# A change to a kernel

A Trainium2 kernel in Tile. Each change is traced through the code before it is run; then its result is given, and at the end why.

## The inputs

From the reference program:

~~~python
D_MODEL = 1024
BATCH = 1
SEQ = 256
DEPTH = 2
CHUNK = 64
Q_BLOCK = 128
D_MIX = D_MODEL
LRU_WIDTH = D_MIX // 2
LRU_BLOCKS = 8
LRU_BLOCK_W = LRU_WIDTH // LRU_BLOCKS
CONV_W = 4
RG_C = 8.0
ATTN_WIDTH = D_MIX - LRU_WIDTH
DIFF_HEADS = 4
DIFF_VDIM = ATTN_WIDTH // DIFF_HEADS
DIFF_DH = DIFF_VDIM // 2
ROPE_THETA = 10000.0
D_IN = 2 * LRU_WIDTH + 3 * ATTN_WIDTH
D_FF = 3 * D_MODEL
N_EXPERTS = 8
TOP_K = 2
N_DENSE = (DEPTH + 1) // 2
N_MOE = DEPTH // 2
EPS = 1e-6
MAX_OFFSET_CHUNKS = 64
kernel_name = 'hybrid_rglru_diffattn_moe_adaln'
~~~

The reference program's inputs, by name, type and shape:

~~~text
x: float32 [1, 256, 1024]
c: float32 [1, 1024]
positions: int32 [1, 256]
ada_w: float32 [2, 1024, 6144]
ada_b: float32 [2, 6144]
ln1_g: float32 [2, 1024]
ln2_g: float32 [2, 1024]
w_in: float32 [2, 1024, 2560]
conv_w: float32 [2, 4, 512]
conv_b: float32 [2, 512]
gate_a_w: float32 [2, 8, 64, 64]
gate_a_b: float32 [2, 512]
gate_x_w: float32 [2, 8, 64, 64]
gate_x_b: float32 [2, 512]
lru_lambda: float32 [2, 512]
lam_q1: float32 [2, 64]
lam_k1: float32 [2, 64]
lam_q2: float32 [2, 64]
lam_k2: float32 [2, 64]
subln_g: float32 [2, 128]
w_out: float32 [2, 1024, 1024]
ffn_w_gate: float32 [1, 1024, 3072]
ffn_w_up: float32 [1, 1024, 3072]
ffn_w_down: float32 [1, 3072, 1024]
moe_router: float32 [1, 1024, 8]
moe_w_gate: float32 [1, 8, 1024, 3072]
moe_w_up: float32 [1, 8, 1024, 3072]
moe_w_down: float32 [1, 8, 3072, 1024]
final_g: float32 [1024]
~~~

## The kernel

This version passes the check below. Parts that the changes do not touch are left out, as marked.

~~~python
import math
from contextlib import ExitStack
import numpy as np
import concourse.bass as bass
import concourse.tile as tile
from concourse import mybir
F32 = mybir.dt.float32
F32R = mybir.dt.float32r
I32 = mybir.dt.int32
U32 = mybir.dt.uint32
AF = mybir.ActivationFunctionType
ALU = mybir.AluOpType
AX = mybir.AxisListType
PSUM = bass.MemoryType.PSUM
P = 128
D = 1024
S = 256
NT = S // P
NK = D // P
L = 2
H = 4
NE = 8
DFF = 3072
NU = DFF // 512
EPS = 1e-6
SCALE = 64 ** -0.5
LINIT = [0.8 - 0.6 * math.exp(-0.3 * l) for l in range(L)]
RAW_BUFS = 10
RAW = 2048
PIECE = 1024
SPLIT_BUFS = 4
AHEAD = 3
# ... lines 33 to 38 stand in the diff
WARM = {"start": [0, 1, 3], "ffn": [1, 4, 7], "mix": [3, 3, 1], "logits": [0, 0], "rank": [3, 2]}
GATE2 = 11
ORDER = 'cst x a posc a inv par w a a w a a pos w a lam a w'
QPOS = 0
# ... lines 43 to 54 stand in the diff
        self.ctx, self.tc, self.nc, self.a = ctx, tc, tc.nc, a
        ctx.enter_context(tc.manual_schedule())
        self.const = ctx.enter_context(tc.tile_pool(name="const", bufs=1))
        self.core = ctx.enter_context(tc.tile_pool(name="core", bufs=1))
        self.rawp = ctx.enter_context(tc.tile_pool(name="rawp", bufs=RAW_BUFS))
        self.whp = ctx.enter_context(tc.tile_pool(name="whp", bufs=SPLIT_BUFS))
# ... lines 61 to 66 stand in the diff
        self.limit = self.first = 1 << 30
# ... lines 68 to 74 stand in the diff
        return t
    def fetch(self):
        i, e = next((i, e) for i, e in enumerate(self.stream) if e[1] is None)
        i -= self.first
# ... lines 79 to 90 stand in the diff
        self.spos += 1
        if self.stream[c][1] is None:
            self.fetch()
        raw = self.stream[c][1][h // PIECE]
        wh = self.whp.tile([P, PIECE], F32R, tag="wh", name="wh")
        wl = self.wlp.tile([P, PIECE], F32R, tag="wl", name="wl")
        nc.scalar.activation(wh, raw, AF.Copy)
        self.rests.append(lambda: nc.vector.tensor_tensor(wl, raw, wh.bitcast(F32), op=ALU.subtract))
        self.ready.append((wh, wl))
        if whole:
            self.split_rest()
    def split_rest(self):
        if self.rests:
            self.rests.pop(0)()
    def quarter(self, n):
        self.tick()
        self.refill()
        return self.piece(n)
# ... lines 109 to 115 stand in the diff
            ps = self.psum.tile([P, P], F32, tag="warm", name="warm")
        for _ in range(n):
            self.nc.tensor.matmul(ps, lhsT=self.ones, rhs=self.ones, start=True, stop=True)
    def after(self, n, fn):
        self.later.append([n, fn])
    def tick(self):
        for e in self.later:
            e[0] -= 1
        due = [e for e in self.later if e[0] <= 0]
        self.later = [e for e in self.later if e[0] > 0]
        for e in due:
            e[1]()
    def flush(self):
        while self.later:
            self.tick()
    def mm3(self, out, xh, xl, wh, wl, start, stop, w_stationary=False):
        mm = self.nc.tensor.matmul
        if w_stationary:
            mm(out, lhsT=wh, rhs=xh, start=start, stop=False)
            mm(out, lhsT=wh, rhs=xl, start=False, stop=False)
            mm(out, lhsT=wl, rhs=xh, start=False, stop=stop)
        else:
            mm(out, lhsT=xh, rhs=wh, start=start, stop=False)
            mm(out, lhsT=xh, rhs=wl, start=False, stop=False)
            mm(out, lhsT=xl, rhs=wh, start=False, stop=stop)
    def setup(self):
        nc, a, const = self.nc, self.a, self.const
        cst = const.tile([P, C_N], F32, name="cst")
# ... lines 144 to 147 left out
        work = self.work
# ... lines 149 to 157 left out
        posc = posc.bitcast(I32)
        dma = nc.sync.dma_start
        dma(ccol, a["ccol"])
        self.ones = const.tile([P, P], F32, name="ones")
        nc.gpsimd.memset(self.ones, 1.0)
        self.csil = const.tile([P, NK], F32, name="csil")
        nc.scalar.activation(self.csil, ccol, AF.Silu)
        first = [a["ada"][0, 0, q, h] for q in range(4) for h in range(2)]
        self.ahead = []
        for what in ORDER.split():
            if what == "a":
                self.ahead.append(self.load(first[len(self.ahead)]))
            elif what == "w":
                self.fetch()
            else:
                dma({"x": self.x, "cst": cst, "par": par, "pos": pos, "lam": lam, "posc": posc, "inv": inv}[what], a[what])
        self.rows = [self.mod_row(0, 0), None, None]
        self.ident = cst[:, C_ID:C_ID + P]
# ... lines 176 to 181 stand in the diff
        for t in range(NT):
            nc.vector.tensor_scalar(ang[:, t * 32:t * 32 + 32], inv, posf[:, t:t + 1], None, op0=ALU.mult)
        magic = 12582912.0
        self.sincos = self.pre.tile([P, 2, NT * 32], F32, name="sincos")
        for i in range(2):
            nc.vector.tensor_scalar(turn, ang, 1.0 / (2 * math.pi), 0.25 * i, op0=ALU.mult, op1=ALU.add)
            nc.vector.tensor_scalar(turn, turn, magic, None, op0=ALU.add)
            nc.vector.tensor_scalar(turn, turn, magic, None, op0=ALU.subtract)
            c1 = 6.28125
            c2 = float(np.float32(round((2 * math.pi - c1) * 2 ** 20) / 2 ** 20))
            c3 = 2 * math.pi - c1 - c2
            nc.vector.scalar_tensor_tensor(red, turn, -c1, ang, op0=ALU.mult, op1=ALU.add)
            nc.vector.scalar_tensor_tensor(red, turn, -c2, red, op0=ALU.mult, op1=ALU.add)
            nc.vector.scalar_tensor_tensor(red, turn, -c3, red, op0=ALU.mult, op1=ALU.add)
            if i:
                nc.vector.tensor_scalar(red, red, math.pi / 2, None, op0=ALU.add)
# ... lines 198 to 210 left out
        nc.vector.tensor_reduce(dots, pr, axis=AX.X, op=ALU.add)
# ... lines 212 to 216 left out
        nc.scalar.activation(u, ab, AF.Exp, scale=-1.0)
# ... lines 218 to 250 left out
        ps = self.psum.tile([P, 512], F32, tag="ada", name="adaps")
# ... lines 252 to 257 left out
        nc.vector.tensor_tensor(row, ps, row, op=ALU.add)
# ... lines 259 to 261 left out
        ps = self.psum.tile([P, 256], F32, tag=bank, name="adaps")
# ... lines 263 to 272 left out
    def ada_sums(self, l, g, half, acc):
        nc = self.nc
        for i in range(NK if half is None else 4):
            raw = self.load(self.a["ada"][l, g, i // 2 + (0 if half is None else 2 * half), i % 2])
            for j in range(2):
                src = raw[:, j * 1024:(j + 1) * 1024]
# ... lines 279 to 281 left out
    def ada_bias(self, l, g, half, n, tag):
        acc = self.work.tile([P, 4 * n], F32, tag=tag, name="sums")
        self.nc.gpsimd.memset(acc, 0.0)
        cols = slice(0, n) if half is None else slice(half * n, half * n + n)
# ... lines 286 to 289 left out
        ps = self.psum.tile([P, n], F32, tag=bank, name="adaps")
# ... lines 291 to 312 left out
        cp = self.psum.tile([P, 4], F32, tag="tr", name="colps")
# ... lines 314 to 322 left out
        cp = self.psum.tile([P, 2, 4], F32, tag="tr", name="colps")
# ... lines 324 to 333 left out
    def mod_cols(self, row, w, name):
        nc = self.nc
        cp = self.psum.tile([P, 4, 4], F32, tag="tr", name="colps")
        for q in range(4):
            nc.tensor.matmul(cp[:, q, :], lhsT=row[:, q * P:(q + 1) * P], rhs=self.sel, start=True, stop=True)
        cols = self.small.tile([P, 2, 4], F32, tag=name, name=name, bufs=1)
# ... lines 340 to 343 left out
        cp = self.psum.tile([P, 2, 4], F32, tag="tr", name="colps")
        for q in range(2):
            nc.tensor.matmul(cp[:, q, :], lhsT=self.rows[2][:, q * P:(q + 1) * P], rhs=self.sel, start=True, stop=True)
        g = self.small.tile([P, 4, 2], F32, tag="gain2", name="gain2", bufs=1)
        lng = self.par[:, l, Q_LN2:Q_LN2 + NK].rearrange("p (j q) -> p j q", j=4)
        nc.vector.scalar_tensor_tensor(g, cp.rearrange("p q j -> p j q"), 1.0, lng, op0=ALU.add, op1=ALU.mult)
        self.gain2 = g.rearrange("p j q -> p (j q)")
    def second_gate(self, banks="row"):
        nc = self.nc
        self.g2 = self.const.tile([P, D], F32, tag="g2", name="g2")
# ... lines 354 to 371 left out
        nc.vector.tensor_scalar(k, v.bitcast(I32), 1, None, op0=ALU.arith_shift_right)
# ... lines 373 to 375 left out
        for _ in range(3):
# ... lines 377 to 381 left out
    def sumsq(self, t, n):
        if n == 0:
            self.ss[t] = self.small.tile([P, 2], F32, tag=f"ss{t}", name="ss")
        junk = self.work.tile([P, 512], F32, tag=self.junk, name="junk", bufs=2)
        self.nc.scalar.activation(junk, self.x[:, t, n * 512:(n + 1) * 512], AF.Square,
                                  accum_out=self.ss[t][:, n:n + 1])
# ... lines 388 to 416 left out
        return self.core.tile([P, D], F32, tag="xn", name=name, bufs=2)
    def flip(self, banks, xn, t, b0):
        for n, ps in enumerate(banks):
            for i in range(2):
                b = b0 + 2 * n + i
                self.nc.tensor.transpose(ps[:, i, t * P:(t + 1) * P], xn[:, b * P:(b + 1) * P], self.ident)
# ... lines 423 to 426 left out
    def modulate(self, hh, hl, b, ps, gain, shift, one=False):
# ... lines 428 to 435 left out
    def cut(self, hi, lo, src, act=False):
        nc = self.nc
        if act:
            nc.scalar.activation(hi, src, AF.Copy)
        else:
            nc.vector.tensor_copy(hi, src)
        nc.vector.tensor_tensor(lo, src, hi.bitcast(F32), op=ALU.subtract)
# ... lines 443 to 457 left out
        wh, wl = self.quarter(2)
        mm = self.nc.tensor.matmul
        tiles = [slice(t * P, (t + 1) * P) for t in range(NT)]
# ... lines 461 to 485 left out
    def rows_by_token(self, ps, xh, xl, first, done, ahead=2):
# ... lines 487 to 509 left out
        tp = self.psum.tile([P, H, P], F32, tag="tr", name="qkT")
# ... lines 511 to 530 left out
    def lru_gates(self, l, which):
# ... lines 532 to 536 left out
        for g in range(2):
# ... lines 538 to 542 left out
            for m in range(2):
                i = 2 * g + m
                nc.scalar.activation(gt[:, i, :], ps[:, m, :], AF.Sigmoid,
                                     bias=self.par[:, l, qb + i:qb + i + 1])
# ... lines 547 to 563 left out
        nc.scalar.activation(self.th, self.th, AF.Sqrt, scale=-1.0)
# ... lines 565 to 570 left out
        for ps in yps:
# ... lines 572 to 579 left out
    def softmax(self, l, qr, kr, hp, t):
        nc = self.nc
        s = self.work.tile([P, 2, 2, S], F32, tag="sm", name="sm", bufs=3)
        ps = [self.psum.tile([P, 2, S], F32, tag="s", name="sps") for _ in range(2)]
        for g in range(2):
            for c in range(2):
                rows = slice(64 * c, 64 * c + 64)
# ... lines 587 to 592 left out
        nc.vector.tensor_reduce(mx, s, axis=AX.X, op=ALU.max, negate=True)
# ... lines 594 to 610 left out
        tp = self.psum.tile([P, 2, NT, P], F32, tag="tr", name="pT")
# ... lines 612 to 633 left out
    def heads_T(self, l, t, o, hi, lo):
        nc = self.nc
        ts = slice(t * P, (t + 1) * P)
        tp = self.psum.tile([P, H, P], F32, tag=("tr", "o0")[t], name="oT")
# ... lines 638 to 642 left out
    def add_to_x(self, t, n, ps, grow):
        nc = self.nc
        ns = slice(n * 512, (n + 1) * 512)
        tmp = self.work.tile([P, 512], F32, tag="rt", name="res", bufs=2)
# ... lines 647 to 649 left out
    def glu_T(self, xh, xl):
        nc = self.nc
        hh = self.work.tile([P, 4, S], F32R, tag="fh", name="fh", bufs=2)
        hl = self.work.tile([P, 4, S], F32R, tag="fl", name="fl", bufs=2)
        sg = [self.work.tile([P, 2, S], F32, tag="sg", name="sg", bufs=2) for _ in range(2)]
# ... lines 655 to 670 left out
    def glu_unit(self, u, nt, xh, xl):
        nc = self.nc
        hh = self.work.tile([P, 4, nt * P], F32R, tag="fh", name="fh", bufs=2)
        hl = self.work.tile([P, 4, nt * P], F32R, tag="fl", name="fl", bufs=2)
        sg = [self.work.tile([P, 512], F32, tag="sg", name="sg", bufs=2) for t in range(nt)]
        gate = [self.psum.tile([P, 512], F32, tag="gu", name="gps") for _ in range(nt)]
        self.columns(gate, xh, xl)
        def act():
            for t in range(nt):
                nc.scalar.activation(sg[t], gate[t], AF.Silu)
        self.after(SILU, act)
        up = [self.psum.tile([P, 512], F32, tag="gu", name="ups") for _ in range(nt)]
        self.columns(up, xh, xl)
        def mul():
            for t in range(nt):
                nc.vector.tensor_tensor(sg[t], sg[t], up[t], op=ALU.mult)
        def flip(t):
            tp = self.psum.tile([P, 4, P], F32, tag="tr", name="hT")
            for b in range(4):
                nc.tensor.transpose(tp[:, b, :], sg[t][:, b * P:(b + 1) * P], self.ident)
            self.after(1, lambda: self.cut(hh[:, :, t * P:(t + 1) * P], hl[:, :, t * P:(t + 1) * P], tp, act=True))
        self.after(MUL0 if u == 0 else MUL, mul)
        for t in range(nt):
            self.after((FLIP0 if u == 0 else FLIP) + t, lambda t=t: flip(t))
# ... lines 695 to 700 stand in the diff
            if i < NU:
                order += [g[i], u[i]]
            if i > 0:
                order.append(d[i - 1])
        for ap in order:
            self.want(ap)
    def mix_start(self, l, xn, setup=None):
        nc = self.nc
        if l == 0:
            for t in range(NT):
                for n in range(2):
                    self.sumsq(t, n)
            for t, y in enumerate(self.inv_rms(*range(NT))):
                xn.append(self.normed(t, y))
        run = lambda steps, n=9: [next(steps, None) for _ in range(n)]
        hh, hl = self.halves("hh"), self.halves("hl")
        zk, zq = [[self.psum.tile([P, 512], F32, tag="z", name="zps") for _ in range(NT)] for _ in range(2)]
        z = self.z = [zq, zk]
        if l == 0:
            steps = self.ada_quarters(self.rows[0])
        banks = {}
        def flip(half, t):
            if t == 0:
                banks[half] = self.flip_banks(2, "hm")
            self.flip(banks[half], xn[t], t, 4 * half)
# ... lines 726 to 780 left out
    def layer_mix(self, l, xn, setup=None):
        nc, after, T = self.nc, self.after, TICKS[l]
# ... lines 783 to 795 left out
        def soft(t, hp):
            steps = self.softmax(l, got["q"], got["k"], hp, t)
# ... lines 798 to 825 left out
        if l == 0:
            first = self.ada(l, 1, self.rows[1])
# ... lines 828 to 850 left out
        ps = [[self.psum.tile([P, 512], F32, tag="wo", name="wops") for _ in range(2)] for _ in range(NT)]
# ... lines 852 to 862 left out
        self.shift2 = self.mod_cols(self.rows[1], 1, "shift2")
# ... lines 864 to 879 left out
    def mix_end(self, l, out):
        gate = self.ada_half(l, 2, 1, self.rows[2], "ada")
# ... lines 882 to 887 left out
    def dense(self, l, out):
        nc = self.nc
        banks, y, gate = self.mix_end(l, out)
        for _ in range(2):
# ... lines 892 to 907 left out
        ps = [[self.psum.tile([P, 512], F32, tag="acc", name="dps") for _ in range(2)] for _ in range(NT)]
        hT = None
# ... lines 910 to 916 left out
        for u in range(NU):
            new = self.glu_T(hh, hl)
            if hT is not None:
                self.down_unit(u - 1, ps, hT)
            hT = new
        self.flush()
        self.rows = [self.pre.tile([P, 512], F32, tag=f"row{g}", name=f"row{g}") for g in range(2)]
# ... lines 924 to 933 left out
    def route(self, out):
        nc, small = self.nc, self.small
        xh = [self.core.tile([P, D], F32R, tag=f"hh{t}", name="xh") for t in range(NT)]
        xl = [self.core.tile([P, D], F32R, tag=f"hl{t}", name="xl") for t in range(NT)]
# ... lines 938 to 969 left out
        for _ in range(HI):
            self.split_next(False)
        best(0)
        nc.vector.tensor_tensor(xl[0], out[0], xh[0].bitcast(F32), op=ALU.subtract)
        best(1)
        self.warm(WARM["rank"][0])
        gate = self.const.tile([P, NT, NE], F32, tag="gates", name="gates")
        mem = self.const.tile([P, NT, NE], F32, tag="member", name="member")
# ... lines 978 to 983 left out
        def gates():
            nc.scalar.activation(e, e, AF.Exp)
            sm = small.tile([P, NT, 1], F32, tag="tops", name="tops")
            nc.vector.tensor_tensor(sm, e[:, :, 0:1], e[:, :, 1:2], op=ALU.add)
            nc.vector.reciprocal(sm, sm)
            nc.vector.tensor_tensor(e, e, sm.to_broadcast([P, NT, 2]), op=ALU.mult)
            nc.vector.tensor_tensor(m, m, e[:, :, :, None].to_broadcast([P, NT, 2, NE]), op=ALU.mult)
            nc.vector.tensor_tensor(gate, m[:, :, 0, :], m[:, :, 1, :], op=ALU.add)
        self.after(4, gates)
        nc.vector.tensor_tensor(xl[1], out[1], xh[1].bitcast(F32), op=ALU.subtract)
        e = small.tile([P, NT, 2], F32, tag="tope", name="tope")
        nc.vector.tensor_tensor(e, top[:, :, 0:2], top[:, :, 0:1].to_broadcast([P, NT, 2]), op=ALU.subtract)
        rk = self.psum.tile([P, NT, NE], F32, tag="rk", name="rk")
        nc.tensor.matmul(rk[:, 0, :], lhsT=self.tri, rhs=mem[:, 0, :], start=True, stop=True)
        nc.tensor.matmul(rk[:, 1, :], lhsT=self.ones, rhs=mem[:, 0, :], start=True, stop=False)
        nc.tensor.matmul(rk[:, 1, :], lhsT=self.tri, rhs=mem[:, 1, :], start=False, stop=True)
        self.warm(WARM["rank"][1])
        self.after(1, lambda: gate2(1))
# ... lines 1002 to 1063 stand in the diff
        parts = []
        for n in range(2):
            ns = slice(n * 512, (n + 1) * 512)
            if last and n == 1:
                yf = work.tile([P, 512], F32, tag="sg", name="yf", bufs=2)
            else:
                yf = self.core.tile([P, 512], F32, tag="row2", name="yf")
            nc.vector.tensor_tensor(yf, y[n], self.g2[:, ns], op=ALU.mult)
            yield
            if last and n == 1:
                parts.append([yf])
                continue
            yy = self.core.tile([P, 2, 512], F32R, tag="xn", name="yy", bufs=2)
            yh, yl = yy[:, 0, :], yy[:, 1, :]
            nc.scalar.activation(yh, yf, AF.Copy)
            yield
            nc.vector.tensor_tensor(yl, yf, yh.bitcast(F32), op=ALU.subtract)
            parts.append((yh, yl))
            yield
        for n in range(2):
            ns = slice(n * 512, (n + 1) * 512)
            for t in range(NT):
                ps = self.psum.tile([P, 512], F32, tag="sc4" if last else "sc", name="scps")
                for i, part in enumerate(parts[n]):
                    p = pt[:, t, :]
                    nc.tensor.matmul(ps, lhsT=p if len(parts[n]) == 2 else p.bitcast(F32), rhs=part, start=(i == 0),
                                     stop=(i == len(parts[n]) - 1))
                yield
                nc.vector.scalar_tensor_tensor(self.x[:, t, ns], ps, gate[:, t, e:e + 1], self.x[:, t, ns],
                                               op0=ALU.mult, op1=ALU.add)
                if last:
                    self.sumsq(t, n)
    def spread(self, ticks, steps):
        ticks = list(ticks)
        def fn():
            n = 0
            while n == 0:
                try:
                    next(steps)
                except StopIteration:
                    return
                n = ticks.pop(0) if len(ticks) > 1 else ticks[0]
            self.after(n, fn)
        self.after(ticks.pop(0), fn)
    def experts(self, out):
# ... lines 1109 to 1170 stand in the diff
            ps = self.psum.tile([P, 4, P], F32, tag="sc", name="gaps2")
            for i in range(4):
                bs = slice((b + i) * P, (b + i + 1) * P)
                for n, (src, t) in enumerate(((xh, 0), (xl, 0), (xh, 1), (xl, 1))):
                    nc.tensor.matmul(ps[:, i, :], lhsT=src[t][:, bs], rhs=pl[:, t, :], start=(n == 0),
                                     stop=(n == 3))
            for i in range(4):
                nc.scalar.activation(ef[:, b + i, :], ps[:, i, :], AF.Identity,
                                     scale=self.gain2[:, b + i:b + i + 1], bias=self.shift2[:, b + i:b + i + 1])
        y = [self.psum.tile([P, 512], F32, tag="ye", name="yps2") for _ in range(2)]
        for u in range(NU):
            pss = []
            for w in ("mg", "mu"):
                raw = [self.load(a[w][e, u, h]).rearrange("p (k c) -> p k c", k=4) for h in range(2)]
                ps = self.psum.tile([P, 512], F32, tag="gu", name="gups2")
                for k in range(NK):
                    nc.tensor.matmul(ps, lhsT=ef[:, k, :], rhs=raw[k // 4][:, k % 4, :], start=(k == 0), stop=(k == NK - 1))
                pss.append(ps)
            s = work.tile([P, 512], F32, tag="sg", name="sg2", bufs=2)
            nc.scalar.activation(s, pss[0], AF.Silu)
            nc.vector.tensor_tensor(s, s, pss[1], op=ALU.mult)
            tp = self.psum.tile([P, 4, P], F32, tag="tr", name="hT2")
            for b in range(4):
                nc.tensor.transpose(tp[:, b, :], s[:, b * P:(b + 1) * P], self.ident)
            hT = work.tile([P, 4, P], F32, tag="fh", name="fh2", bufs=2)
            nc.scalar.activation(hT, tp, AF.Copy)
            raw = [self.load(a["md"][e, u, h]).rearrange("p (b n) -> p b n", b=4) for h in range(2)]
            for n in range(2):
                for b in range(4):
                    nc.tensor.matmul(y[n], lhsT=hT[:, b, :], rhs=raw[n][:, b, :],
                                     start=(u == 0 and b == 0), stop=(u == NU - 1 and b == 3))
        for _ in self.scatter(e, y, pt, gate):
            pass
    def final_gain(self):
        nc = self.nc
        self.fg = self.work.tile([P, D], F32, tag="eh", name="fg", bufs=3)
        row = self.core.tile([P, 512], F32, tag="row2", name="frow")
# ... lines 1208 to 1210 left out
    def final(self):
        nc = self.nc
        o = [[self.work.tile([P, 512], F32, tag=("fh", "fl")[n], name="o", bufs=2) for n in range(2)] for _ in range(NT)]
        for t, n in ((0, 0), (1, 0), (0, 1)):
            ns = slice(n * 512, (n + 1) * 512)
            nc.gpsimd.tensor_tensor(o[t][n], self.x[:, t, ns], self.fg[:, ns], op=ALU.mult)
        for t in range(NT):
            r, = self.inv_rms(t)
            for n in range(2):
                ns = slice(n * 512, (n + 1) * 512)
                if (t, n) == (1, 1):
                    nc.vector.scalar_tensor_tensor(o[t][n], self.x[:, t, ns], r, self.fg[:, ns], op0=ALU.mult,
                                                   op1=ALU.mult)
                else:
                    nc.scalar.activation(o[t][n], o[t][n], AF.Copy, scale=r)
                nc.sync.dma_start(self.a["out"][:, t, ns], o[t][n])
    def build(self):
        a, tc = self.a, self.tc
        for l in range(L):
            for c in range(5):
                self.want(a["win"][l, c])
            for c in (0, 1):
                self.want(a["wout"][l, c])
            if l == 0:
# ... lines 1235 to 1242 stand in the diff
                                   v=[3, 4], o0=[1], o1=[2], wo=[5, 3, 6, 4], row=[1, 2], row1=[2, 1], h=[3, 1, 5, 2],
                                   lps=[6, 4], rk=[6], gT=[6, 7, 5, 0], acc=[3, 4, 1, 2], sums=[5], gu=[0, 5, 6], ye=[1, 2],
                                   sc=[3, 4], sc4=[3, 4, 0, 5]))
        self.ss = {}
        with pool(name="pre", bufs=1) as self.pre:
            for l in range(L):
                with pool(name="mix", bufs=1) as self.work:
                    setup = None
                    if l == 0:
                        xn = []
                        setup = self.setup()
                        next(setup)
                    if l == 0:
                        self.rows[1] = self.mod_row(l, 1)
# ... lines 1257 to 1264 left out
        self.tiles = tiles
# ... lines 1266 to 1272 left out
        self.pool, self.uses, self.at = pool, uses, {u: 0 for u in uses}
# ... lines 1274 to 1276 left out
    def tile(self, shape, dtype, tag, name):
        banks = self.uses[tag]
        b = banks[self.at[tag] % len(banks)]
        self.at[tag] += 1
        n = int(np.prod(shape[1:]))
        t = self.pool.tile([P, 512], dtype, tag=f"bank{b}", name=name, bufs=1)[:, :n]
        if len(shape) == 3:
            t = t.rearrange("p (a b) -> p a b", a=shape[1])
        if len(shape) == 4:
            t = t.rearrange("p (a b c) -> p a b c", a=shape[1], b=shape[2])
        return t
def layout(i):
# ... lines 1289 to 1305 left out
    cols = [1024 + np.arange(1024), np.arange(512), 512 + np.arange(512), 2048 + np.arange(512)]
# ... lines 1307 to 1315 left out
    rows = lambda w: f(np.moveaxis(w.reshape(w.shape[:-2] + (w.shape[-2] // 512, 4, P, 2, 512)), (-3, -2), (-4, -3))).reshape(
# ... lines 1317 to 1345 left out
    gw = np.zeros((L, P, 8, P), np.float32)
    for w, n in enumerate(("gate_a_w", "gate_x_w")):
        g = f(i[n])
        for t in range(4):
            for s in range(2):
                gw[:, s * 64:(s + 1) * 64, w * 4 + t, s * 64:(s + 1) * 64] = g[:, 2 * t + s]
    r["gw"] = gw
    cst = np.zeros((P, C_N), np.float32)
    cst[:, C_ID:C_ID + P] = np.eye(P)
    cst[:, C_TRI:C_TRI + P] = np.triu(np.ones((P, P)), 1)
# ... lines 1356 to 1361 stand in the diff
def kernel(**inputs):
    import concourse.bacc as bacc
    from concourse.bass_utils import run_bass_kernel_spmd
    arrays = layout(inputs)
    nc = bacc.Bacc("TRN2", target_bir_lowering=False, num_devices=1)
    aps = {n: nc.dram_tensor("i_" + n, v.shape, mybir.dt.from_np(v.dtype), kind="ExternalInput").ap()
           for n, v in arrays.items()}
    aps["out"] = nc.dram_tensor("o_out", (P, NT, D), F32, kind="ExternalOutput").ap()
    with tile.TileContext(nc) as tc, ExitStack() as ctx:
        Kernel(ctx, tc, aps).build()
    r = run_bass_kernel_spmd(nc, [{"i_" + n: v for n, v in arrays.items()}], core_ids=[0])
    o = np.asarray(r.results[0]["o_out"])
    return np.ascontiguousarray(o.transpose(1, 0, 2)).reshape(1, S, D)
~~~

## The check

Each version is built for the chip and then run in the instruction-level simulator with its race detector on. The run must end, and the outputs must be finite and agree with the reference within bounds. A version can fail by a data race, a semaphore race, a deadlock, NaN or inf, wrong values, a read of memory that it has not written, or a refusal by the build. The simulator fills memory that was never written with NaN and refuses most reads of bytes that still belong to an earlier tile. Tile gives a tile its slot at its first write; tiles of one tag take their slots in the order in which the code first writes them, while other ready work may be reordered; a deadlock over slots is found when the kernel is built.

## Change 1, to the kernel above

~~~diff
--- before.py
+++ after.py
@@ -33,6 +33,11 @@
 FIRST = [1, 9, 8]
 GATHER = [18, 7, 10]
 SCATTER = [1, 1, 1, 6, 1, 1, 5, 2, 2, 2, 2]
+SCATTER_S = [1, 1, 1, 2, 2, 2, 2]
+PLACES = [0, 5, 1, 2, 6, 3, 4, 7]
+LONG = 5
+BIG = [p < LONG for p in PLACES]
+HALF = P // 2
 HI = 4
 MORE = [0, 0, 0]
 START1 = [1, 0, 1]
@@ -43,12 +48,12 @@
 ONE = 4
 START0 = [0, 2, 0, 2, 0, 2, 0, 0, 0]
 ADA1 = [5, 1, 2]
-SHORT = 48
+SHORT = 12
 FLIP, FLIP0, SILU, MUL, MUL0 = 3, 5, 3, 1, 2
 BOTH = 0
 TICKS = [{"setup": [3, 4, 5, 5, 6, 11], "steps": [1, 1, 1, 4], "rk": [9, 10], "rq": [10, 10], "tk": [10, 11], "tq": [12, 12], "s": [12, 14, 16, 17], "conv": [13, 13], "gate": [14, 14], "decay": 15, "scan": 16, "gelu": 17, "out": [19, 19], "v": 22, "att": [22, 22], "norm": [22, 27], "ada": [12, 12, 12, 15, 15, 16, 19, 19, 20], "fill": [0, 4, 4]}, {"setup": [1, 3, 3, 7, 7, 8, 10], "steps": [1, 1, 1, 4], "rk": [9, 9], "rq": [10, 11], "tk": [10, 10], "tq": [11, 12], "s": [12, 14, 16, 17], "conv": [11, 13], "gate": [14, 14], "decay": 15, "scan": 16, "gelu": 17, "out": [19, 21], "v": 21, "att": [22, 24], "norm": [23, 31], "ada": [7, 9, 10, 10, 15, 15, 16, 17, 18], "fill": [1, 1, 3]}]
-C_ID, C_TRI, C_IOTA, C_SEL = 0, 128, 256, 384
-C_N = 388
+C_ID, C_TRI, C_IOTA, C_SEL, C_TIE, C_PLACE = 0, 128, 256, 384, 388, 396
+C_N = 404
 Q_LN1, Q_LN2, Q_CW, Q_CB, Q_BA, Q_BX, Q_LAM, Q_SUB, Q_N = 0, 8, 16, 32, 36, 40, 44, 48, 49
 class Kernel:
     def __init__(self, ctx, tc, a):
@@ -61,6 +66,7 @@
         self.wlp = ctx.enter_context(tc.tile_pool(name="wlp", bufs=SPLIT_BUFS))
         self.small = ctx.enter_context(tc.tile_pool(name="small", bufs=2))
         self.stream = []
+        self.whole = set()
         self.spos = 0
         self.ready = []
         self.rests = []
@@ -68,7 +74,9 @@
         self.later = []
         self.dbg = {}
     def want(self, ap):
-        self.stream += [[ap[h], None] for h in range(2)]
+        self.stream += [[(lambda h=h: ap[h]), None] for h in range(2)]
+    def split_at(self, i):
+        return i < len(self.stream) and i not in self.whole
     def load(self, ap, pool=None, tag="raw", bufs=RAW_BUFS):
         t = (pool or self.rawp).tile([P, RAW], F32, tag=tag, name="raw", bufs=bufs)
         self.nc.sync.dma_start(t, ap)
@@ -79,12 +87,24 @@
         n = RAW_BUFS + (2 if 0 <= i < SHORT else 1)
         more = (i if i < SHORT else i - SHORT) % n - RAW_BUFS if i >= 0 else -1
         if more < 1:
-            t = self.load(e[0], *((self.moe, "raw2", 1) if more == 0 else ()))
+            t = self.load(e[0](), *((self.moe, "raw2", 1) if more == 0 else ()))
             e[1] = [t[:, h:h + PIECE] for h in range(0, RAW, PIECE)]
         else:
             e[1] = [self.moe.tile([P, PIECE], F32, tag=tag, name="raw", bufs=3) for tag in ("eh", "el")]
+            ap = e[0]()
             for h, t in enumerate(e[1]):
-                self.nc.sync.dma_start(t, e[0][:, h * PIECE:(h + 1) * PIECE])
+                self.nc.sync.dma_start(t, ap[:, h * PIECE:(h + 1) * PIECE])
+    def raws(self, n):
+        assert not self.ready and self.spos * PIECE % RAW == 0
+        out = []
+        for _ in range(n):
+            c = self.spos * PIECE // RAW
+            assert c in self.whole
+            self.spos += RAW // PIECE
+            if self.stream[c][1] is None:
+                self.fetch()
+            out.append([w.rearrange("p (a b) -> p a b", a=2) for w in self.stream[c][1]])
+        return out
     def split_next(self, whole=True):
         nc = self.nc
         c, h = divmod(self.spos * PIECE, RAW)
@@ -109,7 +129,7 @@
     def piece(self, n):
         return [w.rearrange("p (a b) -> p a b", a=n) for w in self.ready.pop(0)]
     def refill(self, most=1 + AHEAD):
-        while len(self.ready) < most and self.spos < self.limit and self.spos * PIECE < RAW * len(self.stream):
+        while len(self.ready) < most and self.spos < self.limit and self.split_at(self.spos * PIECE // RAW):
             self.split_next()
     def warm(self, n):
         if n:
@@ -176,6 +196,8 @@
         self.tri = cst[:, C_TRI:C_TRI + P]
         self.iota = cst[:, C_IOTA:C_IOTA + P]
         self.sel = cst[:, C_SEL:C_SEL + 4]
+        self.tie = cst[:, C_TIE:C_TIE + NE]
+        self.places = cst[:, C_PLACE:C_PLACE + NE]
         self.par = par
         yield
         nc.vector.tensor_copy(posf, posc)
@@ -695,6 +717,66 @@
         return hh, hl
     def down_unit(self, u, ps, hT):
         self.rows_of(ps, hT[0], hT[1], u == 0, u == NU - 1)
+    def glu_half(self, eh):
+        nc = self.nc
+        hT = self.work.tile([P, 4, P], F32, tag="fh", name="hTs", bufs=2)
+        sg = self.work.tile([P, 512], F32, tag="sg", name="sgs", bufs=2)
+        pss = []
+        for name in ("gps", "ups"):
+            ps = self.psum.tile([P, 512], F32, tag="gu", name=name)
+            pss.append(ps)
+            for h in range(2):
+                w = self.raws(2)
+                for i in range(4):
+                    k = 4 * h + i
+                    self.tick()
+                    for c in range(2):
+                        nc.tensor.matmul(ps[c * HALF:(c + 1) * HALF, :], lhsT=eh[:, k, :],
+                                         rhs=w[c][i // 2][:, i % 2, :], start=k == 0, stop=k == NK - 1)
+            if name == "gps":
+                self.after(1, lambda: nc.scalar.activation(sg, pss[0], AF.Silu))
+        def flip():
+            tp = self.psum.tile([P, 4, P], F32, tag="tr", name="hTp")
+            for b in range(4):
+                nc.tensor.transpose(tp[:, b, :], sg[:, b * P:(b + 1) * P], self.ident)
+            self.after(1, lambda: nc.scalar.activation(hT, tp, AF.Copy))
+        self.after(1, lambda: nc.vector.tensor_tensor(sg, sg, pss[1], op=ALU.mult))
+        self.after(3, flip)
+        return hT
+    def down_half(self, i, y, hT):
+        for c in range(2):
+            w = self.raws(2)
+            for b in range(4):
+                self.tick()
+                for n in range(2):
+                    self.nc.tensor.matmul(y[n * HALF:(n + 1) * HALF, :], lhsT=hT[:, b, c * HALF:(c + 1) * HALF],
+                                          rhs=w[n][b // 2][:, b % 2, :], start=i == 0 and c == 0 and b == 0,
+                                          stop=i == 2 and c == 1 and b == 3)
+    def want_half(self, g, u, d):
+        first = len(self.stream)
+        entry = lambda ap, i, h: [lambda: ap(i)[h], None]
+        for i in range(4):
+            if i < 3:
+                for ap in (g, u):
+                    self.stream += [entry(ap, 2 * i + c, h) for h in range(2) for c in range(2)]
+            if i > 0:
+                self.stream += [entry(d, 2 * i - 2 + c, n) for c in range(2) for n in range(2)]
+        self.whole |= set(range(first, len(self.stream)))
+    def want_big(self, g, u, d):
+        for i in range(NU + 1):
+            aps = ([(g, i), (u, i)] if i < NU else []) + ([(d, i - 1)] if i > 0 else [])
+            for ap, n in aps:
+                self.stream += [[(lambda ap=ap, n=n, h=h: ap(n)[h]), None] for h in range(2)]
+    def weights_of(self, j, name):
+        if j == 0:
+            return lambda i: self.a[name][0, i]
+        def chunk(i):
+            if j not in self.regs:
+                self.regs[j] = self.nc.values_load(self.eid[0:1, j:j + 1], engines=[mybir.EngineType.SP], min_val=0,
+                                                   max_val=NE - 1,
+                                                   skip_runtime_bounds_check_because="an entry of a permutation of the experts")
+            return self.a[name][bass.ds(self.regs[j], 1), i].rearrange("o h p c -> (o h) p c")
+        return chunk
     def want_glu(self, g, u, d):
         order = []
         for i in range(NU + 1):
@@ -1002,62 +1084,133 @@
         self.after(GATE2, lambda: self.second_gate("sc"))
         rank = self.const.tile([P, NT, NE], F32, tag="rank", name="rank")
         nc.vector.scalar_tensor_tensor(rank, rk, 1.0, mem, op0=ALU.add, op1=ALU.mult)
-        def most():
-            all_ = self.psum.tile([P, NE], F32, tag="tr", name="all")
-            nc.tensor.matmul(all_, lhsT=self.ones, rhs=mem[:, 0, :], start=True, stop=False)
-            nc.tensor.matmul(all_, lhsT=self.ones, rhs=mem[:, 1, :], start=False, stop=True)
-            cnt = small.tile([P, 1], F32, tag="cnt", name="cnt")
-            nc.vector.tensor_reduce(cnt, all_, axis=AX.X, op=ALU.max)
-            self.most = self.const.tile([P, 1], I32, tag="most", name="most")
-            nc.vector.tensor_copy(self.most, cnt)
-        self.after(9, most)
+        self.rank, self.gate = rank, gate
+        self.spread([9, 3], self.sort(mem))
         return rank, gate, xh, xl
+    def sort(self, mem):
+        nc, const = self.nc, self.const
+        f = [self.small.tile([P, NE], F32, tag=f"sort{i}", name=f"sort{i}", bufs=1) for i in range(5)]
+        cnt, key, place, cap, ef = f
+        q = const.tile([P, NE, NE], F32, tag="order", name="order")
+        self.eid = const.tile([P, NE], I32, tag="eid", name="eid")
+        self.most = const.tile([P, 1], I32, tag="most", name="most")
+        self.rankp, self.gatep, self.over = [const.tile([P, NT, NE], F32, tag=n, name=n)
+                                             for n in ("rankp", "gatep", "over")]
+        tmp = self.small.tile([P, NE, NE], F32, tag="sortq", name="sortq", bufs=1)
+        ks = lambda w: w[:, None, :].to_broadcast([P, NE, NE])
+        js = lambda w: w[:, :, None].to_broadcast([P, NE, NE])
+        all_ = self.psum.tile([P, NE], F32, tag="tr", name="all")
+        nc.tensor.matmul(all_, lhsT=self.ones, rhs=mem[:, 0, :], start=True, stop=False)
+        nc.tensor.matmul(all_, lhsT=self.ones, rhs=mem[:, 1, :], start=False, stop=True)
+        nc.vector.tensor_copy(cnt, all_)
+        nc.vector.scalar_tensor_tensor(key, cnt, float(NE), self.tie, op0=ALU.mult, op1=ALU.add)
+        nc.vector.tensor_tensor(tmp, ks(key), js(key), op=ALU.is_gt)
+        nc.vector.tensor_reduce(place, tmp, axis=AX.X, op=ALU.add)
+        nc.vector.tensor_tensor(q, js(self.places), ks(place), op=ALU.is_equal)
+        nc.vector.tensor_tensor(tmp, q, ks(self.iota[:, 0:NE]), op=ALU.mult)
+        nc.vector.tensor_reduce(ef, tmp, axis=AX.X, op=ALU.add)
+        nc.vector.tensor_copy(self.eid, ef)
+        yield
+        for src, out in ((self.rank, self.rankp), (self.gate, self.gatep)):
+            for t in range(NT):
+                tmp = self.small.tile([P, NE, NE], F32, tag="sortq", name="sortq", bufs=1)
+                nc.vector.tensor_tensor(tmp, q, ks(src[:, t, :]), op=ALU.mult)
+                nc.vector.tensor_reduce(out[:, t, :], tmp, axis=AX.X, op=ALU.add)
+            yield
+        nc.vector.tensor_scalar(cap, place, LONG - 0.5, float(HALF), op0=ALU.is_lt, op1=ALU.mult)
+        nc.vector.tensor_scalar(cap, cap, float(HALF), None, op0=ALU.add)
+        nc.vector.tensor_tensor(self.over, self.rank, cap[:, None, :].to_broadcast([P, NT, NE]), op=ALU.subtract)
+        nc.vector.tensor_tensor(cnt, cnt, cap, op=ALU.subtract)
+        nc.vector.tensor_reduce(key[:, 0:1], cnt, axis=AX.X, op=ALU.max)
+        nc.vector.tensor_scalar(key[:, 0:1], key[:, 0:1], 0.0, None, op0=ALU.max)
+        nc.vector.tensor_copy(self.most, key[:, 0:1])
     def place(self, rank, e, base, out, dt_cols):
         for t in range(NT):
             self.nc.vector.tensor_scalar(out[:, t, dt_cols], self.iota, float(base + 1), rank[:, t, e:e + 1],
                                          op0=ALU.add, op1=ALU.is_equal)
-    def gather_pair(self, e0, rank, xh, xl, tag="sc"):
+    def place_half(self, rank, e, out):
+        io = self.iota[:, None, 0:HALF].to_broadcast([P, 2, HALF])
+        for t in range(NT):
+            self.nc.vector.tensor_scalar(out[:, t, :].rearrange("p (a b) -> p a b", a=2), io, 1.0, rank[:, t, e:e + 1],
+                                         op0=ALU.add, op1=ALU.is_equal)
+    def slots(self, single):
+        pl = self.work.tile([P, NT, 2 * P], F32R, tag="pl", name="pl", bufs=1)
+        if single:
+            self.nc.gpsimd.memset(pl[:, :, P:].bitcast(F32), 0.0)
+        return pl
+    def gather(self, js, xh, xl, pl=None):
         nc, work = self.nc, self.work
-        pl = work.tile([P, NT, 2 * P], F32R, tag="pl", name="pl", bufs=1)
-        for j in range(2):
-            self.place(rank, e0 + j, 0, pl, slice(j * P, (j + 1) * P))
+        first = pl is not None
+        if not first:
+            pl = self.slots(len(js) == 1)
+        rank = self.rank if first else self.rankp
+        for n, j in enumerate(js):
+            cols = slice(n * P, (n + 1) * P)
+            if BIG[j]:
+                self.place(rank, j, 0, pl, cols)
+            else:
+                self.place_half(rank, j, pl[:, :, cols])
         yield
-        pts = []
-        outs = [[work.tile([P, NK, P], F32R, tag=g, name=g, bufs=3) for g in ("eh", "el")] for _ in range(2)]
-        self.pairs.append((outs, pts))
-        def bring(b, ps, j):
-            ef = work.tile([P, 2, P], F32, tag="ef", name="ef", bufs=2)
-            js = slice(j * P, (j + 1) * P)
+        outs = []
+        for j in js:
+            if BIG[j]:
+                outs.append([work.tile([P, NK, P], F32R, tag=g, name=g, bufs=3) for g in ("eh", "el")])
+            else:
+                outs.append([work.tile([P, NK, HALF], F32, tag="eh", name="ef", bufs=3)])
+        def bring(b, ps, n):
+            if BIG[js[n]]:
+                ef = work.tile([P, 2, P], F32, tag="ef", name="ef", bufs=2)
+                w = P
+            else:
+                ef, w = outs[n][0][:, b:b + 2, :], HALF
             for i in range(2):
-                nc.scalar.activation(ef[:, i, :], ps[:, i, js], AF.Identity, scale=self.gain2[:, b + i:b + i + 1],
-                                     bias=self.shift2[:, b + i:b + i + 1])
-            self.cut(outs[j][0][:, b:b + 2, :], outs[j][1][:, b:b + 2, :], ef, act=j == 1 or BOTH)
-        later = []
+                nc.scalar.activation(ef[:, i, :], ps[:, i, n * P:n * P + w], AF.Identity,
+                                     scale=self.gain2[:, b + i:b + i + 1], bias=self.shift2[:, b + i:b + i + 1])
+            if BIG[js[n]]:
+                self.cut(outs[n][0][:, b:b + 2, :], outs[n][1][:, b:b + 2, :], ef, act=n == 1)
         for b in range(0, NK, 2):
-            ps = self.psum.tile([P, 2, 2 * P], F32, tag=tag, name="gaps")
+            ps = self.psum.tile([P, 2, 2 * P], F32, tag="h" if first else "sc", name="gaps")
             for i in range(2):
                 bs = slice((b + i) * P, (b + i + 1) * P)
                 for n, (src, t) in enumerate(((xh, 0), (xl, 0), (xh, 1), (xl, 1))):
                     nc.tensor.matmul(ps[:, i, :], lhsT=src[t][:, bs], rhs=pl[:, t, :], start=(n == 0),
                                      stop=(n == 3))
-            bring(b, ps, 0)
-            self.split_rest()
-            if tag == "sc":
-                bring(b, ps, 1)
+            for n in range(len(js)):
+                bring(b, ps, n)
+                if n == 0:
+                    self.split_rest()
+            if not first:
                 yield
-            else:
-                later.append((b, ps))
-        for j in range(2):
-            if later:
-                for b, ps in later[2 - 2 * j:4 - 2 * j]:
-                    bring(b, ps, 1)
+        for n, j in enumerate(js):
             tp = self.psum.tile([P, NT, P], F32, tag="tr", name="plT")
             for t in range(NT):
-                nc.tensor.transpose(tp[:, t, :], pl[:, t, j * P:(j + 1) * P].bitcast(F32), self.ident)
-            pt = work.tile([P, NT, P], F32R, tag="pt", name="pt", bufs=4)
+                nc.tensor.transpose(tp[:, t, :], pl[:, t, n * P:(n + 1) * P].bitcast(F32), self.ident)
+            pt = work.tile([P, NT, P], F32R, tag="pt", name="pt", bufs=3)
             nc.scalar.activation(pt, tp, AF.Copy)
-            pts.append(pt)
+            self.taken[j] = outs[n], pt
             self.split_rest()
+            yield
+    def scatter_half(self, j, y, pt, last=False):
+        nc = self.nc
+        yf = self.core.tile([P, 512], F32, tag="row2", name="yf")
+        for n in range(2):
+            rows = slice(n * HALF, (n + 1) * HALF)
+            nc.vector.tensor_tensor(yf[rows], y[rows], self.g2[rows, n * 512:(n + 1) * 512], op=ALU.mult)
+        yield
+        pss = {}
+        for t in range(NT):
+            for n in range(2):
+                rows = slice(n * HALF, (n + 1) * HALF)
+                ps = self.psum.tile([P, 512], F32, tag="sc4" if last else "sc", name="scps")
+                nc.tensor.matmul(ps, lhsT=pt[rows, t, :].bitcast(F32), rhs=yf[rows], start=True, stop=True)
+                pss[n] = ps
+            yield
+            for n in range(2):
+                ns = slice(n * 512, (n + 1) * 512)
+                nc.vector.scalar_tensor_tensor(self.x[:, t, ns], pss[n], self.gatep[:, t, j:j + 1], self.x[:, t, ns],
+                                               op0=ALU.mult, op1=ALU.add)
+                if last:
+                    self.sumsq(t, n)
             yield
     def scatter(self, e, y, pt, gate, last=False):
         nc, work = self.nc, self.work
@@ -1109,62 +1262,71 @@
         nc, a = self.nc, self.a
         self.work = self.moe
         self.junk = "sg"
+        pl = self.slots(True)
         rank, gate, xh, xl = self.route(out)
-        self.pairs = []
-        steps = self.gather_pair(0, rank, xh, xl, "h")
+        self.taken = {}
+        steps = self.gather([0], xh, xl, pl)
         next(steps)
         self.split_rest()
         self.spread(FIRST, steps)
         self.tick()
-        for e in range(NE):
-            outs, pts = self.pairs[e // 2]
-            eh, el = outs[e % 2]
-            if e % 2 == 1 and e + 1 < NE:
-                self.spread(GATHER, self.gather_pair(e + 1, rank, xh, xl))
-            if e + 1 == NE:
+        for j in range(NE):
+            outs, pt = self.taken[j]
+            last = j + 1 == NE
+            if j % 2 == 0 and not last:
+                self.spread(GATHER, self.gather([i for i in (j + 1, j + 2) if i < NE], xh, xl))
+            if last:
                 self.after(30, self.final_gain)
-            y = [self.psum.tile([P, 512], F32, tag="ye", name="yps") for _ in range(2)]
             hT = None
-            for u in range(NU):
-                new = self.glu_unit(u, 1, eh, el)
-                if hT is not None:
-                    self.down_unit(u - 1, [y], hT)
-                hT = new
-            if e + 1 < NE:
+            if BIG[j]:
+                y = [self.psum.tile([P, 512], F32, tag="ye", name="yps") for _ in range(2)]
+                for u in range(NU):
+                    new = self.glu_unit(u, 1, *outs)
+                    if hT is not None:
+                        self.down_unit(u - 1, [y], hT)
+                    hT = new
                 self.down_unit(NU - 1, [y], hT)
-                self.spread(SCATTER, self.scatter(e, y, pts[e % 2], gate))
-        self.flush()
-        steps = self.scatter(NE - 1, y, pts[1], gate, last=True)
-        for i in range(4):
-            wh, wl = self.quarter(2)
-            for j in range(2):
-                b = i % 2 * 2 + j
-                self.mm3(y[i // 2], hT[0][:, b, :], hT[1][:, b, :], wh[:, j, :], wl[:, j, :], False, b == 3)
-            if i == 1:
-                for _ in range(3):
-                    next(steps)
+                steps = self.scatter(j, y, pt, self.gatep)
+                ticks = SCATTER
+            else:
+                y = self.psum.tile([P, 512], F32, tag="ye", name="yps")
+                for i in range(3):
+                    new = self.glu_half(outs[0])
+                    if hT is not None:
+                        self.down_half(i - 1, y, hT)
+                    hT = new
+                if last:
+                    self.flush()
+                self.down_half(2, y, hT)
+                steps = self.scatter_half(j, y, pt, last)
+                ticks = SCATTER_S
+            if not last:
+                self.spread(ticks, steps)
         for _ in steps:
             pass
         self.final()
-        self.overflow(rank, gate, xh, xl)
-    def overflow(self, rank, gate, xh, xl):
+        self.overflow(self.gate, xh, xl)
+    def overflow(self, gate, xh, xl):
         nc, tc, a = self.nc, self.tc, self.a
         n = nc.values_load(self.most[0:1, 0:1])
         with tc.If(n > P):
             for e in range(NE):
-                self.stream_plain(e, rank, gate, xh, xl)
+                self.stream_plain(e, P, gate, xh, xl)
+        with tc.If(n > 0):
+            for e in range(NE):
+                self.stream_plain(e, 0, gate, xh, xl)
             for t in range(NT):
                 for n in range(2):
                     self.sumsq(t, n)
             self.final()
-    def stream_plain(self, e, rank, gate, xh, xl):
+    def stream_plain(self, e, base, gate, xh, xl):
         nc, work, a = self.nc, self.work, self.a
         pl = work.tile([P, NT, 2 * P], F32R, tag="pl", name="pl2", bufs=1)[:, :, 0:P]
-        self.place(rank, e, P, pl, slice(0, P))
+        self.place(self.over, e, base, pl, slice(0, P))
         tp = self.psum.tile([P, NT, P], F32, tag="tr", name="plT2")
         for t in range(NT):
             nc.tensor.transpose(tp[:, t, :], pl[:, t, :].bitcast(F32), self.ident)
-        pt = work.tile([P, NT, P], F32R, tag="pt", name="pt2", bufs=4)
+        pt = work.tile([P, NT, P], F32R, tag="pt", name="pt2", bufs=3)
         nc.scalar.activation(pt, tp, AF.Copy)
         ef = work.tile([P, NK, P], F32, tag="el", name="ef2", bufs=3)
         for b in range(0, NK, 4):
@@ -1235,8 +1397,10 @@
                 self.want_glu(a["fg"], a["fu"], a["fd"])
             else:
                 self.first = len(self.stream)
-                for e in range(NE):
-                    self.want_glu(a["mg"][e], a["mu"][e], a["md"][e])
+                self.regs = {}
+                for j in range(NE):
+                    chunks = [self.weights_of(j, n) for n in ("mg", "mu", "md")]
+                    (self.want_big if BIG[j] else self.want_half)(*chunks)
         pool = tc.tile_pool
         ps = self.ctx.enter_context(pool(name="psum", bufs=1, space=PSUM))
         self.psum = Banks(ps, dict(ada=[0], warm=[7], tr=[7], hm=[3, 4], z=[1, 2, 5, 6], x=[3, 4], y=[1, 2], s=[5, 6], lg=[3, 4],
@@ -1356,6 +1520,9 @@
     cst[:, C_IOTA:C_IOTA + P] = np.arange(P)
     for j in range(4):
         cst[32 * j, C_SEL + j] = 1.0
+    cst[:, C_TIE:C_TIE + NE] = NE - 1 - np.arange(NE)
+    cst[:, C_TIE] += NE * (S + 1)
+    cst[:, C_PLACE:C_PLACE + NE] = PLACES
     r["cst"] = cst
     r["final_g"] = f(i["final_g"]).reshape(2, D // 2)
     return r
~~~

### Trace

1. The hunks in order.
 - New constants SCATTER_S, PLACES, LONG, BIG and HALF.
 - SHORT goes from 48 to 12; `cst` grows from 388 to 404 columns.
 - Stream entries become lambdas, `self.whole` marks chunks that are not split, and `raws` hands out raw chunks.
 - `glu_half` and `down_half` use banks gu [0,5,6], tr [7] and ye [1,2], with tags fh and sg.
 - `want_half`, `want_big` and `weights_of` add SP register addressing.
 - `sort` adds tiles in const and small. `gather` replaces `gather_pair`, with tags pl, eh, el, ef and pt (bufs 4 to 3).
 - `scatter_half` uses row2, sc and sc4.
 - The experts loop and the overflow path are rewritten.

2. Is the expert order right? `tmp = ks(key) > js(key)` gives tmp[j,k] = key[k] > key[j], and the sum over k is the place of expert j. Keys are cnt*8 + 7-e, all distinct. Expert 0 gets 8*257 = 2056 extra, and the others reach at most 8*256+6, so its place is 0. PLACES[0] = 0, so slot 0 is expert 0, which matches both `self.a[name][0, i]` and `rank = self.rank if first`. `q[j,k] = places[j] == place[k]` is a permutation, and `ef`, `rankp` and `gatep` select with the same q. BIG is T,F,T,T,F,T,T,F, exactly places 0 to 4, and `LONG - 0.5` gives those cap 128 and the others 64. This agrees.

3. Chunk order for a half expert. The stream has g0,u0; g1,u1,d0; g2,u2,d1; d2, each as four chunks. The loop makes glu 0, glu 1, down 0, glu 2, down 1, down 2. In g/u, h is outer and c inner, and `w = self.raws(2)` under `for h` takes c = 0,1. In d, c is outer and n inner, and `down_half` reads w[n]. `w[c][i // 2][:, i % 2, :]` indexes 1024-column pieces as 2x512. The lambdas bind `ap`, `i` and `h` through arguments or defaults, so no late binding occurs.

4. Does `assert not self.ready` hold at j=1? `refill` stops where `split_at` meets a whole chunk, and each `quarter` pops one, so ready is empty after the last down unit. Are deferred low parts lost at j=0? Four are queued (HI = 4). One `split_rest` follows `next(steps)`, and four more in the b loop plus one after the transpose drain them before the first expert matmul.

5. PSUM accumulation with 64 rows. `ps[c*HALF:(c+1)*HALF, :]` with start at k == 0 for both c: c=0 touches quadrants 0-1 and c=1 quadrants 2-3. The Trainium skill's PSUM page says first_mm clears bits per bank and written quadrant, so the groups are independent. The same holds for `y[n*HALF:...]`. These are different column tiles, which may share a bank. The operands are F32, so the forced column group named there for float32r does not enter.

6. Row tiles in `scatter_half`: n=0 contracts partitions 0-63 and n=1 partitions 64-127. Could they write one bank? Consecutive sc tiles alternate over banks 3 and 4, and sc4 uses four banks, so they do not. For t=1 the bank returns only after `scalar_tensor_tensor` has read it. `pt[64:128]` must repeat the 64 slots: `place_half` writes the pattern through `a=2`, so the transpose carries both copies. `yf[64:128]` is y's second half times g2 columns 512-1023. Consistent.

7. Are results ready in time? A big expert has 8 ticks for unit 0, 12 each for units 1-5 and 4 at the end, total 72, taking four quarters per 1024 rows as the weight layout implies. A half has 3*16 + 3*8 = 72. Gather fires at 18, 25, 35, 45, 55, 65, 75. taken[j+1] appears at 65 < 72, and taken[j+2] at tick 3 of the following expert. Slot 7 alone appears at 65 of j=6. Sort fires at 9, 12, 15, 18 counted before the extra `self.tick()`, so rankp is written at tick 11 of j=0, before 18. `gates` fires at 4, before gatep.

8. Bank 7 deadlock question: gather emits plT transposes and then their ACT copy. Had a flip been emitted without its cut, ACT would wait on PE and PE on ACT. Big flips fall at ticks 13, 19, 31, 43, 55, 67 with cuts one later; half flips at 19, 35, 59. Gather transposes come at 65 and 3, and sort's at 8. At tick 55 gather uses sc only. No collision.
 For sc: big scatter ends at 24, gather begins at 25, and half scatter ends at 7. Closed.

9. Slots. eh (bufs 3) takes j0, chunk 11, j1, j2, and so on. With SHORT = 12 only relative index 11 uses eh/el, and it is split near tick 19, before the eh writes at 25. Later live sets are {2,3,4}, {4,5,6}, {6,7} and then fg: at most three. pt reuse: tile 3 takes tile 0's slot long after scatter(0). ye banks: j1 takes bank 1 and first writes at tick 33, after scatter(0) read it. In gu, three banks rotate and the mul, within the first two ticks after its unit, frees the one needed afterwards.

10. SP: `values_load` for j=1 is emitted at the first fetch of j=1, after `eid` is written at tick 8 of j=0. The wait depends only on earlier work, so it cannot close a cycle. `[bass.ds(reg,1), i]` gives [1,2,P,RAW], rearranged to [2,P,RAW], and [h] is then a chunk.

11. Unwritten bytes: with one slot, `pl[:, :, P:]` is zeroed and `[:, :, 0:P]` is placed, for both slot 0 and slot 7. `sg` in `glu_half` gets all 128 rows, because both c halves are written. The memset goes through an F32 view of a tile later read as F32R. Zeros are exact, but whether the builder accepts that producer is not shown, and the Trainium skill does not say. It stays a small risk.

12. Overflow: over = rank - cap. Base 0 covers over 1..128 and base P covers 129..256; non-members are negative. `most` = max(cnt-cap, 0) is nonnegative. n > 0 always holds when n > P, so `final` reruns after both passes. `n` is rebound only after the second If is entered. The expert index there is the original one, with the original gate.

13. Space: pt saves 1 KiB. Order and sortq (256 B each), three 64 B tiles and small ones add roughly 1 KiB; growth is negligible.

14. Nothing found leads to failure. The riskiest new access is the shared-bank 64-row accumulation, closed by the quadrant split `c * HALF`; next is bank 7 timing, closed by the tick table. The remaining doubt is a builder rule on the zeroed F32R region or the dynamic DMA. The forecast is a pass.

Verdict before the run: it passes the check (chance of passing: 79 in 100).

### Result

The version passed the check. It also gave the right result on a Trainium2 chip.

## Why change 1 passed

A near version deadlocked:

~~~text
DeadlockException: Deadlock detected!
Tile raw_5654 (needed by I-5656, InstDMACopy from kernel.py::96) is waiting for a slot of tag 'eh' of pool 'moe' (bufs=3); all of that tag's slots are held by ef_5388, eh_4962, eh_5389.
If the tiles on a line above must be live at the same time, raise bufs= for their tag or give some of them another tag.
  line 1537, in kernel: with tile.TileContext(nc) as tc, ExitStack() as ctx:
~~~

From that version to this one:

~~~diff
--- before.py
+++ after.py
@@ -49,5 +49,5 @@
 START0 = [0, 2, 0, 2, 0, 2, 0, 0, 0]
 ADA1 = [5, 1, 2]
-SHORT = 48
+SHORT = 12
 FLIP, FLIP0, SILU, MUL, MUL0 = 3, 5, 3, 1, 2
 BOTH = 0
~~~

The easiest place to break was the third slot of tag `eh`. `fetch` sends a chunk there when its index modulo 12 is 11, as long as the index is below `SHORT`. The old kernel could keep `SHORT = 48`: experts 0 and 1 held two slots, the next pair was gathered only during expert 1, and the last such chunk, 47, is expert 1's twelfth, split before that gather writes.

This change starts the gather of slots 1 and 2 during slot 0, by `if j % 2 == 0 and not last`. From tick 25 all three `eh` slots hold experts. `SHORT = 12` leaves only chunk 11, whose pieces are split at about ticks 20 and 21. Every later remainder modulo 11 reaches `more == 0` at most.

The near version differs only in `SHORT = 48`. Its raw tile, likely chunk 23, waits while `ef_5388` (slot 1), `eh_5389` (slot 2) and `eh_4962` (by its order, slot 0) hold the tag. Slot 0 is read until its last unit, whose weights come later in the same stream. The deciding rule, that a tile waits for a free slot of its tag, comes from the message.

The trace in hindsight. The forecast was right. Step 9 decided it: with `SHORT = 12` only relative index 11 uses `eh`/`el`, split before the gather writes at tick 25, and later at most three `eh` tiles are live. The near version's message confirms that this was the real edge. Recounting gives 72 ticks per expert, gather calls at 18 to 75, and the bank 7 flips as listed; 

Step 14 ranked the shared-bank accumulation and bank 7 above this slot. The build, the simulator and the chip accepted the zeroed F32R region of step 11 and the dynamic DMA of step 10. Steps 4, 7 and 9 rest partly on left-out lines for quarter counts and fetch times. Whether the test's inputs enter the overflow branches of step 12 is not shown.

To carry over. When a change gathers expert tiles earlier and streamed weights borrow slots of the same tag, count the live tiles at each borrowing index and confirm that the last borrowed chunk is consumed before the tag fills.
